# A change to a kernel

A Trainium2 kernel in Tile. Each change is traced through the code before it is run; then its result is given, and at the end why.

## The inputs

From the reference program:

~~~python
D_MODEL = 1024
BATCH = 1
SEQ = 512
DEPTH = 2
D_FF = 2816
NORM_EPS = 1e-6
FFN_RES_WEIGHT = 0.5
D_CONV = D_MODEL
CONV_WIDTH = 31
CONV_LN_EPS = 1e-5
MLA_HEADS = 8
Q_LORA = 512
KV_LORA = 256
QK_NOPE = 128
QK_ROPE = 64
V_HEAD = 128
ROPE_THETA = 10000.0
Q_BLOCK = 128
IN_COLS = 2 * D_CONV + Q_LORA + KV_LORA + QK_ROPE
OUT_COLS = D_CONV + MLA_HEADS * V_HEAD
RWKV_HEAD = 64
RWKV_HEADS = D_MODEL // RWKV_HEAD
DECAY_LORA = 64
AAA_LORA = 64
GATE_LORA = 128
RWKV_GN_EPS = 64e-5
N_SHIFT_MIX = 6
kernel_name = 'hybrid_conv_mla_rwkv7_macaron'
~~~

The reference program's inputs, by name, type and shape:

~~~text
x: float32 [1, 512, 1024]
positions: int32 [1, 512]
ffn_norm: float32 [2, 2, 1024]
ffn_w_gate: float32 [2, 2, 1024, 2816]
ffn_w_up: float32 [2, 2, 1024, 2816]
ffn_w_down: float32 [2, 2, 2816, 1024]
mix_norm_even: float32 [1, 1024]
w_in: float32 [1, 1024, 2880]
conv_w: float32 [1, 31, 1024]
conv_b: float32 [1, 1024]
conv_ln_g: float32 [1, 1024]
conv_ln_b: float32 [1, 1024]
q_norm: float32 [1, 512]
w_uq: float32 [1, 512, 1536]
kv_norm: float32 [1, 256]
w_ukv: float32 [1, 256, 2048]
w_out: float32 [1, 2048, 1024]
mix_norm_odd: float32 [1, 1024]
time_mu: float32 [1, 6, 1024]
w_r: float32 [1, 1024, 1024]
w_k: float32 [1, 1024, 1024]
w_v: float32 [1, 1024, 1024]
w_o: float32 [1, 1024, 1024]
w0: float32 [1, 1024]
w1: float32 [1, 1024, 64]
w2: float32 [1, 64, 1024]
a0: float32 [1, 1024]
a1: float32 [1, 1024, 64]
a2: float32 [1, 64, 1024]
g1: float32 [1, 1024, 128]
g2: float32 [1, 128, 1024]
k_k: float32 [1, 1024]
k_a: float32 [1, 1024]
r_k: float32 [1, 16, 64]
ln_x_g: float32 [1, 1024]
ln_x_b: float32 [1, 1024]
final_norm: float32 [1024]
~~~

## The kernel

This version passes the check below. Parts that the changes do not touch are left out, as marked.

~~~python
from contextlib import ExitStack, contextmanager
from itertools import zip_longest
import numpy as np
import concourse.bass as bass
import concourse.tile as tile
from concourse import mybir
from concourse.masks import make_identity
F32 = mybir.dt.float32
F32R = mybir.dt.float32r
I32 = mybir.dt.int32
AF = mybir.ActivationFunctionType
ALU = mybir.AluOpType
AX = mybir.AxisListType
P = 128
T = 512
# ... lines 16 to 20 left out
C = 64
NC = T // C
RAW, UNIT = 8, 4
DVE_CONV = 2
# ... lines 25 to 33 left out
ROWS = slice(0, 64), slice(64, P)
class Weights:
    def __init__(self, k, src, nblocks, name):
        self.k, self.src, self.n, self.name = k, src, nblocks, name
        self.q = self.loaded = 0
        self.raws, self.raw, self.hi, self.lo, self.home = [], None, None, None, k.wpool
    def load(self):
        k, q = self.k, self.loaded
        u, c, m = q // 16, q % 16, min(RAW, self.n - q)
        raw = k.wpool.tile([P, RAW * P], F32, tag="raw", name=f"{self.name}r{q}", bufs=k.nraw)
        k.nc.sync.dma_start(out=raw[:, : m * P], in_=self.src[u, :, c * P : (c + m) * P])
        self.raws.append(raw)
        self.loaded += m
    def next(self, n=1):
        k, nc, q = self.k, self.k.nc, self.q
        if q % RAW == 0:
            if self.loaded == q:
                self.load()
            self.raw = self.raws.pop(0)
        if q % UNIT == 0:
# ... lines 54 to 58 left out
            else:
                self.hi, self.lo = (k.tile(self.name + p, "xs", F32R) for p in "hl")
            nc.scalar.copy(out=self.hi[:, : m * P], in_=part)
            nc.vector.tensor_sub(self.lo[:, : m * P], part, self.hi[:, : m * P].bitcast(F32))
        self.q += n
        s = slice((q % UNIT) * P, (q % UNIT + n) * P)
        return self.hi[:, s], self.lo[:, s]
class Trunk:
    def __init__(self, tc, ctx, vecs):
# ... lines 68 to 70 left out
        self.dram = ctx.enter_context(tc.tile_pool(name="scratch", bufs=1, space=bass.MemoryType.DRAM))
# ... lines 72 to 78 left out
        nc.scalar.activation(out=self.mhalf, in_=self.ones[:, 0:8], func=AF.Copy, scale=-0.5)
        self.rest_mu = self.cpool.tile([P, 6 * KD], F32, name="rest_mu")
        nc.vector.tensor_scalar(out=self.rest_mu, in0=self.col("time_mu", 0, 6 * KD), scalar1=-1.0, scalar2=1.0, op0=ALU.mult, op1=ALU.add)
        self.x = [self.cpool.tile([P, T], F32, name=f"x{f}") for f in range(KD)]
# ... lines 83 to 85 left out
        self.xpool = ctx.enter_context(tc.tile_pool(name="operands", bufs=1))
    @contextmanager
    def phase(self, name, bufs, banks):
        self.bufs = bufs
        with self.tc.tile_pool(name=name, bufs=1, reuse_waits="tile") as self.apool:
# ... lines 91 to 93 left out
    def psum_banks(self, name, banks):
        self.banks = banks
        with self.tc.tile_pool(name=name + "_ps", bufs=1, space=bass.MemoryType.PSUM, reuse_waits="tile") as self.ps:
            yield
    def tile(self, name, tag="t", dt=F32, n=T):
        self.n += 1
        if tag == "xs":
            return self.xpool.tile([P, n], dt, tag=tag, name=f"{name}_{self.n}", bufs=16)
        return self.apool.tile([P, n], dt, tag=tag, name=f"{name}_{self.n}", bufs=self.bufs[tag])
# ... lines 103 to 105 left out
    def psum(self, name, tag="ps"):
        self.n += 1
        return self.ps.tile([P, T], F32, tag=tag, name=f"{name}_{self.n}", bufs=self.banks[tag])
    def col(self, name, k=0, n=1):
        part, c, _ = COLS[name]
        return self.vec[part][:, c + k : c + k + n]
# ... lines 112 to 122 left out
    def split(self, src, name, tag):
        hi, lo = self.tile(name + "h", tag, F32R), self.tile(name + "l", tag, F32R)
        self.nc.scalar.copy(out=hi, in_=src)
        self.nc.vector.tensor_sub(lo, src, hi.bitcast(F32))
        return hi, lo
    def sum_squares(self, tiles, tag="t"):
        nc = self.nc
        sqs = []
        for x in tiles:
# ... lines 132 to 135 left out
            sqs.append(sq)
        return sqs
    def token_mean(self, addends, count, tag="pt", eps=0.0):
        nc = self.nc
        ps = self.psum("tf", tag)
        for i, a in enumerate(addends):
# ... lines 142 to 156 left out
        ps = self.psum("bc", bank)
        nc.tensor.matmul(ps, lhsT=self.ones, rhs=dg, start=True, stop=True)
        return ps
    def await_norm(self, gain):
        self.n += 1
        self.gain, self.xs = gain, []
        self.squares = [self.cpool.tile([P, T], F32, tag="r", name=f"r{self.n}", bufs=2)]
    def finished(self, f):
        nc = self.nc
        g = self.col(self.gain, f)
        sq = self.tile("sq") if f else self.squares[0]
        self.xs.append((self.tile("xh", "xs", F32R), self.tile("xl", "xs", F32R)))
        hi, lo = self.xs[-1]
        def operand():
            nc.scalar.activation(out=hi, in_=self.x[f], func=AF.Copy, scale=g)
# ... lines 172 to 193 left out
    def dense_group(self, n, w, xs, tag="ps", between=None):
        out = [self.psum("grp", tag) for _ in range(n)]
        for k, x in enumerate(xs):
            for ps in out:
                self.product(ps, w.next(), x, k == 0, k == len(xs) - 1)
# ... lines 199 to 202 left out
    def ffn_body(self, name, gu, w_down, coming, gain, out, beside):
        nc = self.nc
        xs, beside = self.xs, iter(beside)
        dn = Weights(self, w_down, NJ * KD, name + "dn")
        first = self.dense_group(2 * FIRST, gu, xs, between=self.norm)
        r, rcol = self.squares[0], self.rcol
        hs, xt = [], []
        for j in range(NJ):
            if j < FIRST:
                ps = first[2 * j : 2 * j + 2]
            else:
                ps = [self.psum("g"), self.psum("u")]
                for p in ps:
                    self.dense(p, gu, xs)
# ... lines 217 to 222 left out
            hs.append(self.split(h, "h", "h"))
            if not coming and 0 <= j - FIRST < 8:
                xt.append(self.turned(*divmod(j - FIRST, 2)))
# ... lines 226 to 236 left out
    def rope_tables(self, pos):
# ... lines 238 to 243 left out
        nc.vector.tensor_scalar_mul(a, a, self.col("inv_freq"))
# ... lines 245 to 253 left out
        nc.scalar.activation(out=self.sin, in_=a, func=AF.Sin, scale=self.col("sign"))
        nc.scalar.activation(out=self.cos, in_=c, func=AF.Sin, scale=-1.0, bias=self.col("half_pi"))
    def rope(self, src, out):
        nc = self.nc
        sw, t = self.tile("sw"), self.tile("rt")
        nc.scalar.copy(out=sw[0:64, :], in_=src[64:128, :])
        nc.scalar.copy(out=sw[64:128, :], in_=src[0:64, :])
        nc.vector.tensor_mul(t, src, self.cos)
        nc.vector.tensor_mul(sw, sw, self.sin)
        nc.vector.tensor_add(out, t, sw)
    def latent(self, zs, gain, r, rcol):
# ... lines 265 to 274 left out
        for k, z in enumerate(zs):
            nc.vector.scalar_tensor_tensor(out=z, in0=z, scalar=self.col(gain, k), in1=rho, op0=ALU.mult, op1=ALU.mult)
            out.append(self.split(z, "lat", "a"))
        return out
    def dense(self, out, w, xs):
        for i, x in enumerate(xs):
            self.product(out, w.next(), x, i == 0, i == len(xs) - 1)
    def mixer(self, pos, *args):
        with self.phase("mixer", {"a": 16, "cx": 9, "cy": KD, "cv": KD + 1, "hp": 2, "p": 8, "t": 5, "ln": 3, "s1": 12}, {"ps": 3, "sc": 2, "pt": 2, "wo": 1}):
            self.load_vectors(self.apool, "mixer")
            self.rope_tables(pos)
            self.hd = self.dram.tile([KD - DVE_CONV, P, 2, T // 2 + 3], F32, name="hd")
            self.causal_mask()
            self.mixer_body(*args)
    def causal_mask(self):
        nc = self.nc
        self.mask = self.apool.tile([P, T], F32, tag="mask", name="mask", bufs=1)
        nc.gpsimd.memset(self.mask, 0.0)
        nc.gpsimd.affine_select(out=self.mask[:, T - P :], in_=self.mask[:, T - P :], pattern=[[-1, P]],
                                compare_op=ALU.is_ge, fill=-1e30, base=0, channel_multiplier=1)
    def shifted(self, c, pa, t):
        h = self.tile("hp", "hp", n=T + 6).rearrange("p (f u) -> p f u", f=2)
# ... lines 297 to 300 left out
    def conv_direct(self, c, h):
        nc = self.nc
        a, out = self.tile("ca", "cy"), self.tile("cv", "cv")
        nc.vector.tensor_scalar(out=a, in0=h, scalar1=self.col("conv_w", 31 * c + 30), scalar2=self.col("conv_d", c), op0=ALU.mult, op1=ALU.add)
        for s in range(1, 31):
            nc.vector.scalar_tensor_tensor(out=a[:, s:], in0=h[:, : T - s], scalar=self.col("conv_w", 31 * c + 30 - s), in1=a[:, s:],
                                           op0=ALU.mult, op1=ALU.add)
        nc.scalar.copy(out=out.rearrange("p (f u) -> p f u", f=2), in_=a.rearrange("p (u f) -> p f u", f=2))
        return out
    def conv_taps(self, c):
        nc = self.nc
        n, row = T // 2, T // 2 + 3
        ps, e = self.psum("cv", "pt"), self.tile("ce", "p")
        out = self.tile("cv", "cv")
        for half in range(2):
            part = slice(n * half, n * half + n)
            d = self.tile("cd", "cx")
            shape = [P, 16, 16, 2]
            nc.vector.tensor_mul(d.rearrange("p (m i f) -> p m i f", i=16, f=2),
                                 self.col("conv_t", 64 * (c - DVE_CONV) + 32 * half, 32).rearrange("p (m f) -> p m f", f=2).unsqueeze(2).to_broadcast(shape),
                                 self.col("diag", 0, 16).unsqueeze(1).unsqueeze(3).to_broadcast(shape))
            xs = []
            for i in range(4):
                if i % 2 == 0:
                    x = self.tile("cx", "cx")
                xs.append(x[:, n * (i % 2) : n * (i % 2) + n])
                src = self.hd[c - DVE_CONV, 64 * half + 16 * i : 64 * half + 16 * i + 16]
                nc.sync.dma_start(out=xs[i], in_=bass.AP(src.tensor, src.offset, [[row, 32], [1, 4], [1, n]]))
            for m in range(4):
                for i in range(4):
                    nc.tensor.matmul(ps[32 * i : 32 * i + 32, n * half + 4 * m : n * half + n], lhsT=d[:, 128 * i + 32 * m : 128 * i + 32 * m + 32],
                                     rhs=xs[i][:, : n - 4 * m], start=m == 0, stop=m == 3, skip_group_check=True)
            nc.scalar.activation(out=e[:, part], in_=ps[:, part], func=AF.Identity, bias=self.col("conv_b", 2 * c + half))
            nc.sync.dma_start(out=out[ROWS[half]], in_=e[:, part])
        return out
    def mixer_body(self, w_in, w_uq, w_uk, w_uv, w_out_attn, w_out_conv, coming):
        nc = self.nc
        scale = (128 + 64) ** -0.5
        xs = self.xs
        w = Weights(self, w_in, 23 * KD, "win")
        first = self.dense_group(3, w, xs, between=self.norm)
        r, rcol = self.squares[0], self.rcol
        cs, z = [], []
        def gated(c):
            ps = []
            for tag in ("ps", "sc"):
                ps.append(first.pop(0) if first else self.psum("cag", tag))
                if c > 1 or c == 1 and tag == "sc":
                    self.dense(ps[-1], w, xs)
            t = self.tile("gl")
            nc.vector.tensor_mul(t, ps[1], r)
            nc.scalar.activation(out=t, in_=t, func=AF.Tanh, scale=0.5)
# ... lines 353 to 355 left out
        for c in range(DVE_CONV):
            pa, t = gated(c)
            hc.append(self.tile("hc", "cy"))
            nc.vector.scalar_tensor_tensor(out=hc[c], in0=pa, scalar=0.5, in1=t, op0=ALU.mult, op1=ALU.mult)
        for i in range(6):
            ps = self.psum("lat")
            self.dense(ps, w, xs)
            z.append(self.tile("z", "cv"))
            nc.scalar.copy(out=z[i], in_=ps)
        ps = self.psum("kpe")
        self.dense(ps, w, xs)
# ... lines 367 to 370 left out
        for par in range(2):
            kpe.append(self.tile("kpe", "a"))
            nc.vector.tensor_scalar_mul(kpe[par], kr, self.col("parity", par))
        xq = self.latent(z[:4], "q_norm", r, rcol)
        xkv = self.latent(z[4:], "kv_norm", r, rcol)
        for c in range(DVE_CONV, KD):
            self.shifted(c, *gated(c))
            if c > DVE_CONV:
                cs.append(self.conv_taps(c - 1))
        cs.append(self.conv_taps(KD - 1))
# ... lines 381 to 384 left out
        for g in range(2):
            wb = [wv.next(4) for _ in range(2)]
            for b in range(4):
# ... lines 388 to 395 left out
                nc.scalar.copy(out=v[b][g], in_=ps)
        wq, wk = Weights(self, w_uq, 12 * 4, "wuq"), Weights(self, w_uk, 16, "wuk")
        def queries(h):
# ... lines 399 to 407 left out
            qn, kn = self.tile("qn", "xs"), self.tile("kn", "xs")
            nc.scalar.copy(out=qn, in_=psq)
            nc.scalar.copy(out=kn, in_=psk)
            return qn, kn, qpe
        def scores(h, qn, kn, qpe):
            out = []
            for i in range(4):
                n, q = (i + 1) * P, slice(i * P, (i + 1) * P)
# ... lines 416 to 420 left out
                nc.vector.tensor_tensor_reduce(out=p[:, :n], in0=ps[:, :n], in1=self.mask[:, T - n :], scale=-scale,
                                               scalar=3e38, op0=ALU.add, op1=ALU.min, accum_out=low)
                nc.scalar.activation(out=p[:, :n], in_=p[:, :n], func=AF.Exp, scale=-1.0, bias=low, accum_out=den)
                nc.vector.reciprocal(den, den)
                nc.vector.tensor_scalar_mul(p[:, :n], p[:, :n], den)
                out.append(p)
            return out
        def values(h, probs):
            po = self.psum("o")
            for i, p in enumerate(probs):
                n, q = (i + 1) * P, slice(i * P, (i + 1) * P)
# ... lines 432 to 435 left out
                nc.scalar.copy(out=pT[:, :n], in_=pt[:, :n])
# ... lines 437 to 439 left out
            return self.split(po, "o", "xs")
# ... lines 441 to 443 left out
        for h in range(8):
# ... lines 445 to 447 left out
            os.append(values(h, probs))
# ... lines 449 to 456 left out
    def close(self, w, xs, groups, tag, old=None):
        f = 0
        for n in groups:
            for ps in self.dense_group(n, w, xs, tag):
# ... lines 461 to 463 left out
    def conv_out(self, cs, w_out):
# ... lines 465 to 471 left out
            nc.vector.tensor_sub(a, a, mu)
        rs = self.spread_psum(self.inv_root(self.token_mean(self.sum_squares(cs, "ln"), D, "wo", 1e-5)), "ln", "wo")
        ys = []
        for c, a in enumerate(cs):
            nc.vector.scalar_tensor_tensor(out=a, in0=a, scalar=self.col("conv_ln_g", c), in1=rs, op0=ALU.mult, op1=ALU.mult)
            y, hi, lo = self.tile("cy", "hp", n=T + 6)[:, :T], self.tile("cyh", "cv", F32R), self.tile("cyl", "cy", F32R)
            nc.scalar.activation(out=y.rearrange("p (u f) -> p f u", f=2), in_=a.rearrange("p (f u) -> p f u", f=2), func=AF.Silu,
                                 bias=self.col("conv_ln_b", c))
            nc.vector.tensor_copy(hi, y)
            nc.vector.tensor_sub(lo, y, hi.bitcast(F32))
            ys.append((hi, lo))
        yield
        wo = Weights(self, w_out, KD * KD, "woc")
        for f in range(KD):
            ps = self.psum("wo", "wo")
            self.dense(ps, wo, ys)
            nc.vector.tensor_add(self.x[f], self.x[f], ps)
            yield
    def time_mix(self, src, coming):
        bufs = {"t": 13, "s": 6, "mx": 2, "q": 4, "so0": 2, "so1": 2, "m": 3, "hidh": 1, "hidl": 1}
        with self.phase("rwkv", bufs, {"ps": 2, "xy": 4, "pt": 2}):
            self.load_vectors(self.apool, "rwkv")
            self.recur(*self.time_mix_inputs(src), coming)
    def keep(self, name, dt=F32, n=T):
        return self.apool.tile([P, n], dt, tag=name, name=name, bufs=1)
    def time_mix_inputs(self, src):
        nc = self.nc
        def derived(name, src, mul, add):
            out = self.keep(name, n=src.shape[1])
            nc.vector.tensor_scalar(out=out, in0=src, scalar1=mul, scalar2=add, op0=ALU.mult, op1=ALU.add)
            return out
        self.half_w0 = derived("half_w0", self.col("w0", 0, KD), 0.5, 0.0)
        self.half_a0 = derived("half_a0", self.col("a0", 0, KD), 0.5, 0.0)
        self.half_ka = derived("half_ka", self.col("k_a", 0, KD), 0.5, 0.0)
        self.rest_ka = derived("rest_ka", self.col("k_a", 0, KD), -0.5, 1.0)
        self.neg_kk = derived("neg_kk", self.col("k_k", 0, KD), -1.0, 0.0)
        self.resets = self.apool.tile([P, T], F32, tag="resets", name="resets", bufs=1)
        nc.gpsimd.memset(self.resets, 1.0)
        nc.gpsimd.memset(self.resets[:, ::C], 0.0)
        self.zero = self.keep("zero", n=2)
        nc.gpsimd.memset(self.zero, 0.0)
# ... lines 513 to 519 stand in the diff
        spill = self.dram.tile([KD, P, T], F32, name="spill")
        for k in range(KD):
            self.nc.sync.dma_start(out=spill[k], in_=self.x[k])
        hid, hg = self.lora_hidden(src["w_lora1"])
        xn = self.x
        w = {n: Weights(self, src[n], m, n) for n, m in
             (("w_r", 64), ("w_k", 64), ("w_v", 64), ("w_o", 64), ("w_g2", 8))}
        high = self.tc.high_priority
        self.yall = self.early_tile("ys", F32).rearrange("p (f t) -> p f t", f=KD)
        self.ys = [self.yall[:, f] for f in range(KD)]
        uv = self.keep("uv", n=KD * 2 * T).rearrange("p (f t) -> p f t", f=KD)
        self.pb, self.uv = uv, uv.rearrange("p f (c j v) -> p f c j v", c=NC, j=2)
        k, r, v = (self.project(xn, m, w[n], PROJ_GROUPS[n]) for m, n in ((2, "w_k"), (0, "w_r"), (3, "w_v")))
        raw, *wa = (self.tile("wa", "q", dt, n=KD * P) for dt in (F32, F32R, F32R))
# ... lines 534 to 540 stand in the diff
                vectors.append(self.decays(f, [t[:, f * P : (f + 1) * P] for t in wa], hid))
                if f:
                    self.chunk_vectors(f - 1, *vectors[f - 1])
        with high():
            self.chunk_vectors(7, *vectors[7])
        for f in range(KD):
            ps = next(r)
            with high():
                self.readout(f, self.receptance(f, ps, self.tile("ro", "s")))
            if f in (0, 4):
                self.solve(f // 4)
        for f in range(KD):
            ps = next(v)
            with high():
                self.values(f, ps)
                if f in (3, 5):
                    self.merge(f // 5)
        return hg, w, spill
    def gates(self, hg, w):
        nc = self.nc
        self.gate = []
# ... lines 562 to 570 stand in the diff
        old = []
        for k in range(KD):
            old.append(self.tile("xo"))
            self.nc.sync.dma_start(out=old[k], in_=spill[k])
        gated = gated + [self.split(self.ys[f], "yo", "xs") for f in range(4, KD)]
        self.await_norm(*coming)
        self.close(w, gated, RWKV_GROUPS, "xy", old)
    def split_early(self, f):
        return self.split_late(f, self.tile("yoh", "xs", F32R), self.tile("yol", "xs", F32R), slice(0, T - P))
    def split_late(self, f, hi, lo, ts=slice(T - P, T)):
        self.nc.scalar.copy(out=hi[:, ts], in_=self.ys[f][:, ts])
        self.nc.vector.tensor_sub(lo[:, ts], self.ys[f][:, ts], hi[:, ts].bitcast(F32))
        return hi, lo
    def project(self, xn, m, w, groups):
        xs = []
        for n in groups:
            out = [self.psum("pr", "xy") for _ in range(n)]
            for k in range(KD):
                if len(xs) <= k:
                    xs.append(self.mix_tile(xn, m, k))
                for ps in out:
                    self.product(ps, w.next(), xs[k], k == 0, k == KD - 1)
            yield from out
    def mix_tile(self, xn, i, k):
        c = KD * i + k
        nc = self.nc
        hi, lo = (self.tile(n, "xs", F32R) for n in ("xmh", "xml"))
        t = self.tile("mx", "mx")
        nc.scalar.activation(out=t, in_=xn[k], func=AF.Copy, scale=self.rest_mu[:, c : c + 1])
        nc.vector.scalar_tensor_tensor(out=t[:, 1:], in0=xn[k][:, : T - 1], scalar=self.col("time_mu", c), in1=t[:, 1:],
                                       op0=ALU.mult, op1=ALU.add)
        nc.scalar.copy(out=hi, in_=t)
        nc.vector.tensor_sub(lo, t, hi.bitcast(F32))
        return hi, lo
    def decays(self, f, w, hid):
        nc = self.nc
        pw, pa = self.psum("w", "xy"), self.psum("a", "xy")
        for n, (wp, hp) in enumerate(((0, 0), (0, 1), (1, 0))):
            for ps, q in zip((pw, pa), ROWS):
                nc.tensor.matmul(ps, lhsT=w[wp][q], rhs=hid[hp][q], start=n == 0, stop=n == 2)
        k = self.ys[f]
        s, a, gate, nkk = (self.tile(n) for n in ("s", "a", "gate", "nkk"))
        nc.scalar.activation(out=s, in_=pw, func=AF.Tanh, scale=0.5, bias=self.half_w0[:, f : f + 1])
        nc.scalar.activation(out=a, in_=pa, func=AF.Tanh, scale=0.5, bias=self.half_a0[:, f : f + 1])
        nc.vector.tensor_scalar(out=s, in0=s, scalar1=0.5, scalar2=0.5, op0=ALU.mult, op1=ALU.add)
        nc.vector.tensor_tensor_scan(out=s, data0=self.resets, data1=s, initial=0.0, op0=ALU.mult, op1=ALU.add)
        nc.scalar.activation(out=nkk, in_=k, func=AF.Copy, scale=self.neg_kk[:, f : f + 1])
        nc.scalar.activation(out=gate, in_=a, func=AF.Identity, scale=self.half_ka[:, f : f + 1], bias=self.rest_ka[:, f : f + 1])
        nc.vector.tensor_mul(k, k, gate)
        nc.scalar.activation(out=gate, in_=nkk, func=AF.Square)
        n = self.small("nk", 8)
        nc.vector.tensor_scalar_max(n, self.head_sums(gate), 1e-24)
        nc.gpsimd.tensor_tensor(out=n, in0=n, in1=self.mhalf, op=ALU.pow)
        return s, a, gate, nkk, n
    def chunk_vectors(self, f, c, a, e, nkk, n):
        nc = self.nc
        g, i = f // 4, f % 4
        pd, be = self.pb[:, f, :T], self.pb[:, f, T:]
        nc.scalar.activation(out=pd, in_=c, func=AF.Exp, scale=-DECAY)
        nc.scalar.activation(out=c, in_=c, func=AF.Exp, scale=DECAY)
        nc.gpsimd.tensor_copy(self.pc[:, f, :], pd[:, C - 1 :: C])
        nc.scalar.copy(out=e.rearrange("p (h v) -> p h v", v=64), in_=n.unsqueeze(2).to_broadcast([P, 8, 64]))
        inv = self.psum("sp", "pt")
        for b in range(4):
            nc.tensor.transpose(inv[:, b * P : (b + 1) * P], e[:, b * P : (b + 1) * P], self.ident)
        nc.vector.tensor_mul(nkk, nkk, inv)
        nc.vector.scalar_tensor_tensor(out=a, in0=a, scalar=1.0, in1=nkk, op0=ALU.add, op1=ALU.mult)
        nc.vector.scalar_tensor_tensor(out=be, in0=a, scalar=-0.5, in1=c, op0=ALU.mult, op1=ALU.mult)
        al, pv = (t.rearrange("p (c t) -> p c t", c=NC) for t in (nkk, pd))
        nc.vector.tensor_mul(al[:, :, 1:], al[:, :, 1:], pv[:, :, : C - 1])
        nc.vector.tensor_mul(c, c, self.ys[f])
        self.by_chunk(self.ard[:, f // 2, :, f % 2, 0], nkk)
        for j in range(2):
            r = ROWS[j]
            self.by_chunk(self.kbd[:, g, r, i, j], c[r])
# ... lines 646 to 652 stand in the diff
        nc.vector.tensor_mul(ro, pr, self.pb[:, f, :T])
        return ro
    def readout(self, f, ro):
        nc = self.nc
        self.by_chunk(self.ard[:, f // 2, :, f % 2, 1], ro)
        eb = self.tile("eb", "s")
        nc.vector.tensor_mul(eb.rearrange("p (c t) -> p c t", c=NC), self.chunk_products(self.pb[:, f, T:], ro).rearrange("p (c t) -> p c t", c=NC),
                             self.col("mask", C, C).unsqueeze(1).to_broadcast([P, NC, C]))
        self.by_chunk(self.ebd[:, f // 4, :, f % 4], eb)
    def by_chunk(self, out, t):
        self.nc.sync.dma_start(out=out.rearrange("c p t -> p c t"), in_=t.rearrange("p (c t) -> p c t", c=out.shape[0]))
    def chunk_products(self, a, b):
        ps = self.psum("ab")
        for c in range(NC):
            t = slice(c * C, c * C + C)
            for j in range(2):
                self.nc.tensor.matmul(ps[ROWS[1 - j], t], lhsT=a[ROWS[j], t], rhs=b[ROWS[j], t], start=True, stop=True)
        return ps
    def solve(self, g):
        nc = self.nc
        lt = self.tile("ls", "q", n=1024).rearrange("p (s t) -> p s t", s=32)
        tt = self.tile("ts", "q", n=1024).rearrange("p (s t) -> p s t", s=32)
        for h in range(2):
            s = slice(32 * h, 32 * h + 32)
            self.nc.sync.dma_start(out=lt[64 * h : 64 * h + 64], in_=self.ld[g][s, :, :, :, s].rearrange("s j i c t -> (j i c) s t"))
        nc.gpsimd.memset(tt, 0.0)
        nc.gpsimd.memset(tt.rearrange("p s t -> p (s t)")[:, ::33], 1.0)
        for j in range(31):
            shape = [P, j + 1, 31 - j]
            o = self.tile("so", f"so{g}", n=256)[:, : (j + 1) * (31 - j)].rearrange("p (s t) -> p s t", s=j + 1)
# ... lines 683 to 723 stand in the diff
        for j in range(2):
            nc.gpsimd.memset(uv[ROWS[1 - j], :, j], 0.0)
        vf = self.tile("vf")
        nc.scalar.copy(out=vf, in_=pv)
        ps = self.psum("vt")
        for c in range(NC):
            for j in range(2):
                h = slice(64 * j, 64 * j + 64)
                nc.tensor.matmul(ps[h, c * 64 : c * 64 + 64], lhsT=vf[:, c * C : c * C + C], rhs=self.col("center", 64 * j, 64),
                                 start=True, stop=True)
        for j in range(2):
            h = slice(64 * j, 64 * j + 64)
            nc.scalar.copy(out=uv[h, :, j], in_=ps[h].rearrange("p (c v) -> p c v", c=NC))
        ps = self.psum("bo", "pt")
        nc.tensor.matmul(ps, lhsT=self.col("same", 0, P), rhs=self.ys[f], start=True, stop=True)
        y = self.ys[f]
        nc.vector.tensor_mul(y, vf, ps)
    def head_sums(self, x):
        ps = self.psum("hs")
        for b in range(4):
            self.nc.tensor.matmul(ps[:, 2 * b : 2 * b + 2], lhsT=x[:, b * P : (b + 1) * P], rhs=self.col("same", 0, P)[:, ::64],
                                  start=True, stop=True)
        return ps[:, 0:8]
    def early_tile(self, name, dt):
        return self.early.tile([P, KD * T], dt, tag="early", name=name, bufs=1)
    def lora_load(self, w_lora, h):
        raw = self.wpool.tile([P, RAW * P], F32, tag="raw", name=f"wl1_{h}", bufs=self.nraw)
        self.nc.sync.dma_start(out=raw, in_=w_lora[:, h])
        return raw
    def lora_rows(self, wm, raw, k, shift):
        nc = self.nc
        w = raw[:, (k % 4) * 256 : (k % 4 + 1) * 256]
        wh, wl = wm[:, :256], wm[:, 256:]
        for i, cols in ((1, slice(0, 64)), (4, slice(64, P)), (5, slice(P, 256))):
            c = KD * i + k
            m = self.col("time_mu", c) if shift else self.rest_mu[:, c : c + 1]
            nc.scalar.activation(out=wh[:, cols], in_=w[:, cols], func=AF.Copy, scale=m)
            nc.vector.scalar_tensor_tensor(out=wl[:, cols], in0=w[:, cols], scalar=m, in1=wh[:, cols].bitcast(F32),
                                           op0=ALU.mult, op1=ALU.subtract)
    def lora_early(self, w_lora):
# ... lines 764 to 766 left out
        for k in range(EARLY):
            for shift in range(2):
                self.lora_rows(self.wm[:, (2 * k + shift) * T : (2 * k + shift + 1) * T], raw, k, shift)
            yield
    def lora_hidden(self, w_lora):
# ... lines 772 to 774 left out
        for k in range(KD):
            if k >= EARLY and raw is None:
                raw = self.lora_load(w_lora, 1)
            for shift in range(2):
                if k < EARLY:
                    wm = self.wm[:, (2 * k + shift) * T : (2 * k + shift + 1) * T]
                else:
                    wm = self.wpool.tile([P, UNIT * P], F32R, tag=("whi", "wlo")[shift], name=f"wm{k}{shift}", bufs=self.nsplit)
                    self.lora_rows(wm, raw, k, shift)
                wh, wl = wm[:, :256], wm[:, 256:]
                for n in range(2):
                    q = slice(P * n, P * n + P)
                    self.product(hs[2 * n + shift], (wh[:, q], wl[:, q]), self.xs[k], k == 0, k == KD - 1)
            if k == 0:
                with self.tc.high_priority():
                    self.norm()
        r = self.squares[0]
        xn = self.x
        for k in range(KD):
            nc.vector.scalar_tensor_tensor(out=xn[k], in0=self.x[k], scalar=self.col("mix_norm_odd", k), in1=r, op0=ALU.mult, op1=ALU.mult)
        t = self.tile("hid")
        hid, gate = ([self.keep(n + p, F32R) for p in "hl"] for n in ("hid", "hg"))
        def combine(t, cur, prev):
            before = self.tile("hp")
            nc.vector.tensor_mul(t, cur, r)
            nc.vector.tensor_mul(before, prev, r)
            nc.vector.tensor_add(t[:, 1:], t[:, 1:], before[:, : T - 1])
        combine(t, *hs[:2])
        nc.scalar.activation(out=t[0:64], in_=t[0:64], func=AF.Tanh)
        nc.scalar.copy(out=hid[0], in_=t)
        nc.vector.tensor_sub(hid[1], t, hid[0].bitcast(F32))
        t = self.tile("hg")
        combine(t, *hs[2:])
        nc.scalar.activation(out=t, in_=t, func=AF.Tanh, scale=0.5)
        nc.vector.tensor_scalar(out=t, in0=t, scalar1=0.5, scalar2=0.5, op0=ALU.mult, op1=ALU.add)
        nc.scalar.copy(out=gate[0], in_=t)
        nc.vector.tensor_sub(gate[1], t, gate[0].bitcast(F32))
        return hid, gate
    def recur(self, hg, w, spill, coming):
        nc = self.nc
        lo, hi = ROWS
        pairs = [(i, j, ROWS[j], ROWS[1 - j]) for i in range(4) for j in range(2)]
        states = [[self.x[2 * n + b].rearrange("p (i j v) -> p i j v", i=4, j=2) for b in range(2)] for n in range(2)]
        for s in states:
# ... lines 819 to 834 stand in the diff
            kb = self.tile("kb", "s").rearrange("p (i j t) -> p i j t", i=4, j=2)
            self.nc.sync.dma_start(out=kb, in_=self.kbd[c, b])
            if c % 2 == 0:
                load(c // 2, b)
            ar, eb = loaded[b]
            now = slice(C * (c % 2), C * (c % 2) + C)
            ps = self.psum("bt")
            for i in range(4):
                nc.tensor.transpose(ps[:, i * P : i * P + P], kb[:, i].rearrange("p j t -> p (j t)"), self.ident)
            bt = self.tile("bt")
            nc.scalar.copy(out=bt, in_=ps)
            ps = self.psum("G")
            for i, j, r, x in pairs:
                nc.tensor.matmul(ps[r, P * i : P * i + P], lhsT=kb[r, i, j], rhs=ar[i // 2][r, i % 2, :, now], start=True, stop=True)
            m = half(self.tile("m", "m", n=256))
            ps = ps.rearrange("p (i t) -> p i t", i=4)
            def mask(r, part):
                return self.col("mask", C * part, C)[r].unsqueeze(1).to_broadcast([r.stop - r.start, 4, C])
            nc.vector.tensor_mul(m, ps[:, :, 0:C], mask(slice(0, P), 0))
            for j in range(2):
                nc.scalar.copy(out=kb[ROWS[1 - j], :, j], in_=eb[ROWS[1 - j], :, now])
                nc.vector.tensor_mul(kb[ROWS[j], :, j], ps[ROWS[j], :, C:], mask(ROWS[j], 1))
            xy = self.psum("xy", "xy")
            for i in range(4):
                nc.tensor.matmul(xy[lo, P * i : P * i + P], lhsT=m[:, i], rhs=self.uv[:, 4 * b + i, c].rearrange("p j v -> p (j v)"),
                                 start=i == 0, stop=False, skip_group_check=True)
# ... lines 861 to 869 stand in the diff
            if c % 2 == 0:
                ys[b] = self.tile("y", "mx" if c % 4 == 0 else ("hidh", "hidl")[b])
            xv = xy.rearrange("p (i j v) -> p i j v", i=4, j=2)
            if c:
                for i in range(4):
                    for j in range(2):
                        nc.tensor.matmul(xy[ROWS[j], P * i : P * i + P], lhsT=ar[i // 2][:, i % 2, j],
                                         rhs=old[:, i].rearrange("p j v -> p (j v)"), start=False, stop=False, skip_group_check=True)
            for j in range(2):
                nc.scalar.copy(out=half(xp, ROWS[1 - j]), in_=xv[lo, :, j])
# ... lines 880 to 886 stand in the diff
            yield
            if c < NC - 1:
                ds = self.psum("ds", "pt")
                for i, j, r, x in pairs:
                    nc.tensor.matmul(ds[r, 64 * i : 64 * i + 64], lhsT=bt[:, P * i + 64 * j : P * i + 64 * j + 64], rhs=self.uv[:, 4 * b + i, c, j],
                                     start=True, stop=True)
                for j in range(2):
                    r, s = ROWS[j], new[ROWS[j], :, j]
                    inc = half(ds, r)
                    if c:
                        nc.vector.tensor_add(s, inc, old[r, :, j])
                        inc = s
                    nc.vector.tensor_mul(s, inc, self.pc[r, fs, c : c + 1].to_broadcast([64, 4, 64]))
                yield
            for i, j, r, x in pairs:
                nc.tensor.matmul(xv[hi, i, j], lhsT=kb[:, i, j], rhs=self.uv[:, 4 * b + i, c, j], start=False, stop=True,
                                 skip_group_check=True)
            nc.scalar.copy(out=ys[b][ROWS[c % 2]], in_=xy[hi])
        def group_norm(b):
            y, sq, n = ys[b], self.tile("ysq"), self.small("gn", 8)
            nc.scalar.activation(out=sq, in_=y, func=AF.Square)
            nc.vector.tensor_reduce(out=n, in_=sq.rearrange("p (h v) -> p h v", h=8), axis=AX.X, op=ALU.add)
            nc.vector.tensor_scalar(out=n, in0=n, scalar1=1.0 / 64, scalar2=64e-5, op0=ALU.mult, op1=ALU.add)
            nc.gpsimd.tensor_tensor(out=n, in0=n, in1=self.mhalf, op=ALU.pow)
            y = y.rearrange("p (h v) -> p h v", h=8)
            nc.vector.tensor_mul(y, y, n.unsqueeze(2).to_broadcast([P, 8, 64]))
            normed[b] = ys[b]
        def turn(p, b):
            yt, y = self.psum("yt", "pt"), normed[b]
            for i in range(4):
# ... lines 917 to 924 stand in the diff
        for c in range(NC - 1):
            ready.update({(c + 1, b): before(c + 1, b) for b in range(2)})
            for _ in zip_longest(*(chain(c, b, *ready.pop((c, b))) for b in range(2))):
                pass
            for b in range(2):
                if c % 2:
                    group_norm(b)
                elif c:
                    turn(c // 2 - 1, b)
        gated = [self.split_early(f) for f in range(4)]
        for _ in zip_longest(*(chain(NC - 1, b, *ready.pop((NC - 1, b))) for b in range(2))):
            pass
        with self.tc.high_priority():
            group_norm(0)
            turn(NC // 2 - 1, 0)
            for f in range(4):
                self.split_late(f, *gated[f])
        group_norm(1)
        turn(NC // 2 - 1, 1)
        self.time_mix_output(gated, w["w_o"], spill, coming)
    def turned(self, b, h):
        ps, out = self.psum("xt", "pt"), self.tile("xt", "xt")
        for i in range(4):
            self.nc.tensor.transpose(ps[:, i * P : (i + 1) * P], self.x[4 * h + i][:, b * P : (b + 1) * P], self.ident)
        self.nc.scalar.copy(out=out, in_=ps)
        return out
    def final(self, dn, hs, xt, rcol, gain, out):
        nc = self.nc
        gains = self.x[:2]
        for h in range(2):
            nc.sync.dma_start(out=gains[h], in_=gain[h * T : (h + 1) * T].partition_broadcast(P))
        half_r = self.small("hr")
        nc.vector.tensor_scalar_mul(half_r, rcol, 0.5)
        acc = [[self.psum("d", "ps" if b < 3 else "pt") for _ in range(2)] for b in range(4)]
        def add(j, b, h, w):
            x = [a[:, b * P : (b + 1) * P] for a in hs[j]]
            self.product(acc[b][h], x, w, j == 0, j == NJ - 1)
        for j in range(NJ - ENDING):
            for h in range(2):
                w = dn.next(4)
                for b in range(4):
                    add(j, b, h, w)
        ws = []
        for j in range(NJ - ENDING, NJ):
            for h in range(2):
                dn.home = self.xpool if len(ws) < 8 else dn.k.wpool
                ws.append(dn.next(4))
        for b in range(4):
            ss, ys = self.small("ss", 2), []
            for h in range(2):
# ... lines 975 to 980 left out
                ys.append(y)
# ... lines 982 to 986 left out
            nc.scalar.activation(out=ys[1], in_=ys[1], func=AF.Copy, scale=n)
            for h in range(2):
                nc.sync.dma_start(out=out[b * P : (b + 1) * P, h * T : (h + 1) * T], in_=ys[h])
def trunk(tc, ins, out):
    with ExitStack() as ctx:
# ... lines 992 to 996 left out
        with tc.tile_pool(name="early", bufs=1) as k.early:
# ... lines 998 to 1001 left out
PARTS = {
# ... lines 1003 to 1005 left out
    "rwkv": [("w0", KD), ("a0", KD), ("k_k", KD), ("k_a", KD), ("r_k", KD),
             ("ln_x_g", KD), ("ln_x_b", KD), ("mask", P), ("center", P), ("same", P)],
}
def _col_layout():
    n = 0
    for part, names in PARTS.items():
# ... lines 1012 to 1015 left out
        PARTS[part] = slice(start, n)
    return n
NCOLS = _col_layout()
def pack_vectors(inp):
    v = np.zeros((P, NCOLS), np.float32)
    def put(name, rows):
        a = np.asarray(rows, np.float32)
        v[:, COLS[name][2] : COLS[name][2] + a.shape[1]] = a
    def channels(name, a):
        put(name, np.asarray(a).reshape(-1, P).T)
# ... lines 1026 to 1034 left out
    put("conv_w", np.asarray(inp["conv_w"][0]).T.reshape(KD, P, 31)[:DVE_CONV].transpose(1, 0, 2).reshape(P, -1))
    put("conv_d", np.asarray(inp["conv_b"][0]).reshape(KD, P).T[:, :DVE_CONV])
    i = np.arange(P)
    put("diag", i[:, None] // 8 == np.arange(16)[None, :])
    put("conv_b", np.asarray(inp["conv_b"][0]).reshape(2 * KD, 64).T.repeat(2, 0))
    for name in ("mix_norm_odd", "w0", "a0", "k_k", "k_a", "r_k", "ln_x_g", "ln_x_b"):
# ... lines 1041 to 1043 left out
    s, t = p[:, None] % C, np.arange(C)[None, :]
    put("mask", np.concatenate([s < t, s <= t], 1))
    same = p[:, None] // 64 == p[None, :] // 64
# ... lines 1047 to 1054 left out
def pack_blocks(blocks):
    out = np.zeros((-(-len(blocks) // 16), P, 2048), np.float32)
    for q, b in enumerate(blocks):
# ... lines 1058 to 1063 left out
        yield from ((k, o) for k in range(nk) for o in outputs[n : n + size])
        n += size
def pack_weights(inp):
# ... lines 1067 to 1085 left out
    for pair in range(4):
        a, b = 2 * pair * 192, (2 * pair + 1) * 192
        cols.append(np.concatenate([a + 128 + half, b + 128 + half, a + 160 + half, b + 160 + half]))
# ... lines 1089 to 1108 left out
def kernel(**inputs):
# ... lines 1110 to 1116 left out
    arrays["x"] = np.ascontiguousarray(inp["x"][0].T.reshape(KD, P, T).transpose(1, 0, 2))
    nc = bacc.Bacc("TRN2", target_bir_lowering=False, num_devices=1)
    ins = {k: nc.dram_tensor(k, a.shape, mybir.dt.from_np(a.dtype), kind="ExternalInput").ap() for k, a in arrays.items()}
    out = nc.dram_tensor("out", (T, D), F32, kind="ExternalOutput").ap()
# ... lines 1121 to 1123 left out
    return np.ascontiguousarray(r.results[0]["out"]).reshape(1, T, D)
~~~

## The check

Each version is built for the chip and then run in the instruction-level simulator with its race detector on. The run must end, and the outputs must be finite and agree with the reference within bounds. A version can fail by a data race, a semaphore race, a deadlock, NaN or inf, wrong values, a read of memory that it has not written, or a refusal by the build. The simulator fills memory that was never written with NaN and refuses most reads of bytes that still belong to an earlier tile. Tile gives a tile its slot at its first write; tiles of one tag take their slots in the order in which the code first writes them, while other ready work may be reordered; a deadlock over slots is found when the kernel is built. The race detector takes semaphore waits and drains, with what follows from them, as order. Queue order serves between TensorE's matmuls and transposes, except in the row-tile case below; on another engine it does not order a compute instruction's write after an earlier compute instruction's read, whatever the distance. It also counts as data races, when nothing orders them, two engines on one PSUM bank and 32-partition quadrant, reads included; two matmuls from different row tiles of one tiling mode into one bank and quadrant; and two Pool instructions in which different Q7 cores both read or both write the same 16 partitions, the cores being counted from each operand's start partition. A wait on an engine's compute instruction covers its earlier compute instructions. Most reads of SBUF or PSUM bytes last written under another tensor's name are refused, padding included.

## Change 1, to the kernel above

~~~diff
--- before.py
+++ after.py
@@ -513,7 +513,7 @@
         self.pc = self.keep("pc", n=KD * NC).rearrange("p (f c) -> p f c", f=KD)
         self.kbd = self.dram.tile([NC, 2, P, 4, 2, C], F32, name="kbd")
         self.ard = self.dram.tile([NC // 2, 4, P, 2, 2, 2 * C], F32, name="ard")
-        self.ebd, self.ud = (self.dram.tile([NC // 2, 2, P, 4, 2 * C], F32, name=n) for n in ("ebd", "ud"))
+        self.ebd = self.dram.tile([NC // 2, 2, P, 4, 2 * C], F32, name="ebd")
         self.ld = [self.dram.tile([C, 2, 4, NC, C], F32, name=f"ld{g}") for g in range(2)]
         self.td = [self.dram.tile([P, 32, 32], F32, name=f"td{g}") for g in range(2)]
         self.tnd = [self.dram.tile([64, 32, 32], F32, name=f"tnd{g}") for g in range(2)]
@@ -534,7 +534,7 @@
         self.nc.sync.dma_start(out=raw, in_=src["w_wa"])
         nc.scalar.copy(out=wa[0], in_=raw)
         nc.vector.tensor_sub(wa[1], raw, wa[0].bitcast(F32))
-        vectors = []
+        vectors, self.inverse = [], []
         for f in range(KD):
             nc.scalar.copy(out=self.ys[f], in_=next(k))
             with high():
@@ -562,9 +562,8 @@
         for f in range(KD):
             ps = self.psum("g2", "xy")
             self.product(ps, w.next(), hg, True, True)
-            if f % 2 == 0:
-                self.gate.append(self.tile("gate", "q", n=2 * T).rearrange("p (f t) -> p f t", f=2))
-            nc.scalar.activation(out=self.gate[f // 2][:, f % 2], in_=ps, func=AF.Copy, scale=self.col("ln_x_g", f))
+            self.gate.append(self.x[4 + f] if f < 4 else self.tile("gate", "xs"))
+            nc.scalar.activation(out=self.gate[f], in_=ps, func=AF.Copy, scale=self.col("ln_x_g", f))
             nc.vector.scalar_tensor_tensor(out=self.ys[f], in0=self.ys[f], scalar=self.col("ln_x_b", f), in1=ps, op0=ALU.add, op1=ALU.mult)
     def time_mix_output(self, gated, w, spill, coming):
         nc = self.nc
@@ -646,7 +645,7 @@
             self.by_chunk(self.kbd[:, g, r, i, 1 - j], be[r])
         nc.scalar.copy(out=a, in_=self.chunk_products(be, nkk))
         for j in range(2):
-            self.nc.sync.dma_start(out=self.ld[g][:, j, i], in_=a[ROWS[1 - j]].rearrange("p (c t) -> p c t", c=NC))
+            self.nc.sync.dma_start(out=self.ld[g][:, j, i], in_=a[ROWS[j]].rearrange("p (c t) -> p c t", c=NC))
     def receptance(self, f, pr, ro):
         nc = self.nc
         nc.vector.scalar_tensor_tensor(out=self.ys[f], in0=pr, scalar=self.col("r_k", f), in1=self.ys[f], op0=ALU.mult, op1=ALU.mult)
@@ -683,41 +682,42 @@
             nc.vector.tensor_mul(o, lt[:, j : j + 1, j + 1 :].to_broadcast(shape), tt[:, : j + 1, j : j + 1].to_broadcast(shape))
             nc.vector.tensor_add(tt[:, : j + 1, j + 1 :], tt[:, : j + 1, j + 1 :], o)
         self.nc.sync.dma_start(out=self.td[g], in_=tt)
-        for h in range(4):
-            t = slice(8 * h, 8 * h + 8)
-            tn = self.tile("tn", f"so{g}", n=256).rearrange("p (t s) -> p t s", s=32)
+        for h in range(2):
+            t = slice(16 * h, 16 * h + 16)
+            tn = self.tile("tn").rearrange("p (t s) -> p t s", s=32)
             nc.scalar.copy(out=tn[0:64], in_=tt[0:64, :, t].rearrange("p s t -> p t s"))
             self.nc.sync.dma_start(out=self.tnd[g][:, t], in_=tn[0:64])
     def merge(self, g):
         nc = self.nc
+        lq, tq, uq, zq = (self.tile(n).rearrange("p (x t) -> p x t", t=32) for n in ("lq", "tq", "uq", "zq"))
+        for n in range(4):
+            self.nc.sync.dma_start(out=lq[32 * n : 32 * n + 32], in_=self.ld[g][0:32].rearrange("s j i c t -> s (j i c) t")[:, n::4, 32:64])
+        td, tnd = self.td[g][64], self.tnd[g][0]
+        for out, src in ((tq, tnd), (uq, td)):
+            self.nc.sync.dma_start(out=out, in_=bass.AP(src.tensor, src.offset, [[32, P], [4096, 16], [1, 32]]))
         us = [self.tile("u", "q", n=2 * T).rearrange("p (x t) -> p x t", t=C) for _ in range(2)]
         for n, u in enumerate(us):
             nc.gpsimd.memset(u, 0.0)
             for j in range(2):
                 for h in range(2):
                     s, x = slice(32 * h, 32 * h + 32), 64 * h + 32 * j + 16 * n
-                    self.nc.sync.dma_start(out=u[ROWS[1 - j]][s, :, s], in_=self.td[g][x : x + 16].rearrange("x s t -> s x t"))
-        lq, tq, uq, zq = (self.tile(n).rearrange("p (x t) -> p x t", t=32) for n in ("lq", "tq", "uq", "zq"))
-        for n in range(4):
-            q, x = slice(32 * n, 32 * n + 32), slice(16 * n, 16 * n + 16)
-            self.nc.sync.dma_start(out=lq[q], in_=self.ld[g][0:32].rearrange("s j i c t -> s (j i c) t")[:, x, 32:64])
-            self.nc.sync.dma_start(out=tq[q], in_=self.tnd[g][x].rearrange("x t s -> t x s"))
-            self.nc.sync.dma_start(out=uq[q], in_=self.td[g][64 + 16 * n : 80 + 16 * n].rearrange("x s t -> s x t"))
+                    self.nc.sync.dma_start(out=u[ROWS[j]][s, :, s], in_=self.td[g][x : x + 16].rearrange("x s t -> s x t"))
         ps = self.psum("z")
         for x in range(16):
             for n in range(4):
                 q = slice(32 * n, 32 * n + 32)
                 nc.tensor.matmul(ps[q, 32 * x : 32 * x + 32], lhsT=lq[q, x], rhs=tq[q, x], start=True, stop=True)
         nc.scalar.copy(out=zq.rearrange("p x t -> p (x t)"), in_=ps)
-        for n in range(4):
-            q, j = slice(32 * n, 32 * n + 32), n // 2
-            rows = slice(64 - 64 * j, 96 - 64 * j)
+        for n, u in enumerate(us):
             ps = self.psum("u", "pt")
-            for x in range(16):
-                nc.tensor.matmul(ps[rows, 32 * x : 32 * x + 32], lhsT=zq[q, x], rhs=uq[q, x], start=True, stop=True)
-            nc.scalar.copy(out=us[n % 2][rows, :, 32:64], in_=ps[rows].rearrange("p (x t) -> p x t", t=32))
-        for i in range(4):
-            self.by_chunk(self.ud[:, g, :, i], us[i // 2][:, NC * (i % 2) : NC * (i % 2) + NC].rearrange("p c t -> p (c t)"))
+            for m in range(16):
+                for j in range(2):
+                    q, x = slice(m % 4 * 32, m % 4 * 32 + 32), 8 * j + 4 * n + m // 4
+                    nc.tensor.matmul(ps[64 * j : 64 * j + 32, 32 * m : 32 * m + 32], lhsT=zq[q, x], rhs=uq[q, x], start=True, stop=True)
+            for j in range(2):
+                rows = slice(64 * j, 64 * j + 32)
+                nc.scalar.copy(out=u[rows, :, 32:64], in_=ps[rows].rearrange("p (x t) -> p x t", t=32))
+        self.inverse.append(us)
     def values(self, f, pv):
         nc = self.nc
         uv = self.uv[:, f]
@@ -819,16 +819,13 @@
             for b in range(2):
                 for j in range(2):
                     nc.gpsimd.memset(s[b][ROWS[j], :, 1 - j], 0.0)
-        loaded, inverse = [None, None], [None, None]
+        loaded = [None, None]
         def load(p, b):
             ar = [self.tile("ar", "xs").rearrange("p (i j t) -> p i j t", i=2, j=2) for _ in range(2)]
             eb = self.tile("ebt", "xs").rearrange("p (i t) -> p i t", i=4)
             for t, src in ((ar[0], self.ard[p, 2 * b]), (ar[1], self.ard[p, 2 * b + 1]), (eb, self.ebd[p, b])):
                 self.nc.sync.dma_start(out=t, in_=src)
             loaded[b] = ar, eb
-        def load_inverse(p, b):
-            inverse[b] = self.tile("ut", "xs").rearrange("p (i t) -> p i t", i=4)
-            self.nc.sync.dma_start(out=inverse[b], in_=self.ud[p, b])
         def half(t, r=slice(0, P)):
             return t[r, 0:256].rearrange("p (i v) -> p i v", i=4)
         def before(c, b):
@@ -861,9 +858,7 @@
             nc.tensor.matmul(xy[hi, 0:2], lhsT=m[:, 0], rhs=self.zero, start=True, stop=False, skip_group_check=True)
             return [a[:, :, :, now] for a in ar], kb, bt, xy
         def chain(c, b, ar, kb, bt, xy):
-            if c % 2 == 0:
-                load_inverse(c // 2, b)
-            u = inverse[b][:, :, C * (c % 2) : C * (c % 2) + C]
+            us = self.inverse[b]
             old, new = (states[(c + n) % 2][b] for n in range(2))
             fs = slice(4 * b, 4 * b + 4)
             xp = self.tile("xp")
@@ -880,7 +875,7 @@
             yield
             tx = self.psum("tx", "pt")
             for i, j, r, x in pairs:
-                nc.tensor.matmul(tx[x, 64 * i : 64 * i + 64], lhsT=u[x, i], rhs=xp[x, 64 * i : 64 * i + 64], start=True, stop=True)
+                nc.tensor.matmul(tx[x, 64 * i : 64 * i + 64], lhsT=us[i // 2][x, NC * (i % 2) + c], rhs=xp[x, 64 * i : 64 * i + 64], start=True, stop=True)
             for j in range(2):
                 x = ROWS[1 - j]
                 nc.scalar.copy(out=self.uv[x, fs, c, j], in_=half(tx, x))
@@ -917,8 +912,8 @@
                 nc.tensor.transpose(yt[:, i * P : i * P + P], y[:, i * P : i * P + P], self.ident)
             yt, g = (t.rearrange("p (i t) -> p i t", i=4) for t in (yt, self.tile("gy")))
             fs, ts = slice(4 * b, 4 * b + 4), slice(p * P, p * P + P)
-            for i in range(2):
-                nc.vector.tensor_mul(g[:, 2 * i : 2 * i + 2], yt[:, 2 * i : 2 * i + 2], self.gate[2 * b + i][:, :, ts])
+            for i in range(4):
+                nc.vector.tensor_mul(g[:, i], yt[:, i], self.gate[4 * b + i][:, ts])
             nc.vector.tensor_add(self.yall[:, fs, ts], self.yall[:, fs, ts], g)
         ready, ys, normed = {(0, b): before(0, b) for b in range(2)}, [None, None], [None, None]
         self.gates(hg, w["w_g2"])
~~~

### Trace

1. Hunks in order.
- DRAM tile `ud` is dropped.
- `self.inverse` becomes an empty list.
- `gates`: the gate tiles move from tag "q" (4 tiles) to `self.x[4..7]` and four "xs" tiles.
- `chunk_vectors`: the `ld` store reads `a[ROWS[j]]` instead of `a[ROWS[1 - j]]`.
- `solve`: `tn` becomes 2 tiles of tag "t", 16 columns each.
- `merge`: new access patterns for `lq`, `tq`, `uq`. Rows of `u` change from `ROWS[1 - j]` to `ROWS[j]`. The second matmul loop is rebuilt into 2 PSUM tiles of tag "pt". `us` ("q") is kept in SBUF and not stored to `ud`.
- `recur`: `load_inverse` is removed.
- `chain`: `us = self.inverse[b]`, and `tx` takes `lhsT=us[i // 2][x, NC * (i % 2) + c]`.
- `turn`: 4 multiplies by `self.gate[4 * b + i][:, ts]`.

2. Head swap in `ld`. `chunk_products` writes `ps[ROWS[1 - j], t]` from head j, so `a[ROWS[j]]` holds head 1-j. Now `ld[g][:, j]` holds head 1-j. `u[ROWS[j]]` is filled from `td` index `32 * j`, so rows `ROWS[j]` hold head 1-j. `tx` reads `us[..][x]` with `x = ROWS[1 - j]`, which holds head j, the head that `xp` has at `ROWS[1 - j]`. The two swaps cancel.

3. `solve`. `tn` is [P, 16, 32], 512 floats, exactly one tile of T. h=0 covers t 0..15 and h=1 covers t 16..31, so all of `tnd[g]` is written. Only `tn[0:64]` is written and read.

4. New gathers. System index is s = 32j + 8i + c, range 0..63.
- `lq[32n + row, x]` takes system n + 4x through `n::4`.
- `tq` uses `[[32, P], [4096, 16], [1, 32]]` on `tnd`, with 1024 floats per system. Partition p gives offset 32p, which is system p//32 and row p%32. Step x adds 4 systems, so the system is 4x + n, matching `lq`.
- The last element is 127·32 + 15·4096 + 31 = 65535, inside `tnd`'s 65536 floats.
- `uq` starts at `td[g][64]`, offset 65536, and ends at 131071, the last of 128·1024. Both are in bounds and written by `solve(g)`.
- Were these hand-built reads left untracked? They keep `src.tensor`, and Tile tracks dependencies by the tile's access history, so each read follows the store to that tile.

5. Values of the second loop. `us[n][ROWS[j]]` holds systems 32j + 16n + m. The loop uses quadrant m%4 and x = 8j + 4n + m//4, which is system 4x + m%4 = 32j + 16n + m. Check n=1, j=1, m=15: x=15, quadrant 3, system 63. The output goes to rows 64j..64j+31, columns 32m, and is copied to `u[rows, :, 32:64]`. In `chain`, slot 8(i%2) + c of `us[i // 2]` is system 32j + 8i + c. The arithmetic agrees.

6. PSUM placement of the second loop. `ps = self.psum("u", "pt")` is [128, 512] fp32, 2 KiB per partition, one bank. The Trainium skill, TensorE: Matmul & The Clock Gate, says the row tile comes from the operands' start partition and the column tile from the output's start partition. Each matmul has K=32, M=32. Trips for n=0:
- m=0, j=0: row 0, output quadrant 0, columns 0..31.
- m=0, j=1: row 0, quadrant 2.
- m=1, j=0: row 32, quadrant 0, columns 32..63.
- m=1, j=1: row 32, quadrant 2.
- m=6, j=0: row 64, quadrant 0.
- m=15, j=1: row 96, quadrant 2.

Do different row tiles write one bank and quadrant? Yes: m=0 and m=1 at j=0 both write quadrant 0 of this bank, from row tiles 0 and 32, in the same 32×32 mode.

7. Is there an order between them? All operands of both matmuls come from `zq` and `uq`. The first matmul already waits for the `zq` copy and the `uq` load, so the later ones need no further wait. They write disjoint columns, and Tile gives two TensorE instructions queue order only. The check does not accept queue order across row tiles. The Trainium skill, PSUM — Partial Sum Buffer, states that different row tiles cannot access one bank at the same time, that software must synchronise them, and that disjoint addresses in one bank and quadrant still collide. The old loop took a fresh `ps` per n, with q fixed, so each bank saw one row tile. The "z" loop writes `ps[q]` from operands at `q`, one quadrant per row tile. The new loop is a race on every schedule, first in `merge(0)` after `values(3)`.

8. Slots of "q", bufs 4. First writes in order: `raw`, `wa[0]`, `wa[1]`, `lt0`, then `tt0`, `lt1`, `tt1`, and `us` twice per merge.
- `tt0` takes the slot of `raw`, freed by the `tensor_sub`.
- `lt1` and `tt1` take the `wa` slots, freed after `decays(7)`.
- The four `us` tiles take the slots of `lt0`, `tt0`, `lt1` and `tt1`, each freed when its solve stores finish.
- They live to the end, and no later "q" tile is printed now that the gates have left. Four tiles sit in four slots with no cycle.

9. Slots of "xs", 16. The four gates live until the last `turn`.
- Before the last chain, `split_early` holds 8 tiles and `load(3, b)` holds 6, written earlier. With the gates that is 4 + 8 + 6 = 18.
- The `eb` tiles are last read in `before(7, b)`, which frees 2 and leaves 16.
- During c=5, `load(3)` needs 6 slots while pair 2 still holds 4 `ar`: 4 + 4 + 6 = 14.
- In the output, `split(ys[4..7])` needs 8 more after the `ar` tiles and gates are freed: 16.
- `finished` then needs further tiles while `close` reads `gated`. The group sizes are left out, and this count is unchanged by the diff.

The count fits with no margin, so a slot deadlock is not shown.

10. `self.x[4..7]` as gates. States use `x[0..3]` (`2 * n + b`). The spill and the `mix_tile` reads come before the write in `gates`, and Tile orders the write after those reads on the tile. `close` rewrites `x[f]` after the last `turn` has read it. Each gate is written whole before its first read.

11. Tag "t", 13 slots. It gains 2 short-lived `tn` per solve. `lq`, `tq`, `uq`, `zq` were already "t" tiles. Each `tn` is freed by its own store and waits on nothing later. Tag `so{g}` keeps its 256-float size.

12. `tx` in `chain`. Operands start at `x`, and the output is `tx[x]`, so row tile 64 writes partitions 64..127 and row tile 0 writes 0..63. The quadrants differ. The lower-left blocks of `u` are the zeros from `memset`.

13. Weighing. Index mapping, bounds and slot counts close, with "xs" full at 16 as the small remaining chance of a build deadlock. The fault of steps 6 and 7 is certain on every schedule: four row tiles write quadrants 0 and 2 of one "pt" bank with queue order alone. The forecast is a PSUM bank race in `merge(0)`, met before any output is compared.

Verdict before the run: it fails with a data race (chance of passing: 5 in 100).

### Result

The version failed with a data race.

~~~text
PsumBankConflict: PSUM bank conflict (core 0): PE WRITE(u_1433_13591) and the earlier PE WRITE(u_1433_13591) both use PSUM bank 6, partitions 0-31, and nothing orders them: the earlier instruction is PE instruction #7504 and engine PE is only synchronized with PE instructions through #7498. PSUM collision: two Tensor Engine matmuls from different row tiles (stationary operands at SBUF partitions 0 and 32, tiling mode 32x32) write the same PSUM bank quadrant (partitions 0-31 and 0-31) without ordering. The PE array runs different row tiles of one tiling mode concurrently; on trn2 this is NRT error 1004 (PSUM_COLLISION) at 4 or more fp32 columns per matmul and silently wrong sums at 1-2 columns.
Prior Instruction I-13592 :  PE Matmult wait:S[Activation_49]>=1114 out=[dt.float32@u_1433_13591_set:[[512, 32], [1, 32]]] in=[dt.float32@uq_1428_13505_set:[[512, 32], [1, 32]], dt.float32@zq_1429_13506_set:[[512, 32], [1, 32]]] start_tensor_calc=True stop_tensor_calc=True tile_size=(32, 32) tile_position=(0, 0) 
Current Instruction I-13594 :  PE Matmult out=[dt.float32@u_1433_13591_set+32:[[512, 32], [1, 32]]] in=[dt.float32@uq_1428_13505_set+16384:[[512, 32], [1, 32]], dt.float32@zq_1429_13506_set+16384:[[512, 32], [1, 32]]] start_tensor_calc=True stop_tensor_calc=True tile_size=(32, 32) tile_position=(32, 0) 
~~~

## Trying a fix

Steps 6 and 7 found this fault. I-13592 and I-13594 are `m` = 0 and 1 at `j` = 0: stationary operands at partitions 0 and 32, both writing partitions 0-31 of bank 6. Each bank needs one row tile, so `ps` is now taken per operand quadrant.

~~~diff
--- before.py
+++ after.py
@@ -709,13 +709,14 @@
                 nc.tensor.matmul(ps[q, 32 * x : 32 * x + 32], lhsT=lq[q, x], rhs=tq[q, x], start=True, stop=True)
         nc.scalar.copy(out=zq.rearrange("p x t -> p (x t)"), in_=ps)
-        for n, u in enumerate(us):
+        for m in range(4):
+            q = slice(32 * m, 32 * m + 32)
             ps = self.psum("u", "pt")
-            for m in range(16):
-                for j in range(2):
-                    q, x = slice(m % 4 * 32, m % 4 * 32 + 32), 8 * j + 4 * n + m // 4
-                    nc.tensor.matmul(ps[64 * j : 64 * j + 32, 32 * m : 32 * m + 32], lhsT=zq[q, x], rhs=uq[q, x], start=True, stop=True)
+            for x in range(16):
+                rows, t = slice(x // 8 * 64, x // 8 * 64 + 32), x % 8 * 32
+                nc.tensor.matmul(ps[rows, t : t + 32], lhsT=zq[q, x], rhs=uq[q, x], start=True, stop=True)
             for j in range(2):
                 rows = slice(64 * j, 64 * j + 32)
-                nc.scalar.copy(out=u[rows, :, 32:64], in_=ps[rows].rearrange("p (x t) -> p x t", t=32))
+                for n, u in enumerate(us):
+                    nc.scalar.copy(out=u[rows, m::4, 32:64], in_=ps[rows, P * n : P * n + P].rearrange("p (x t) -> p x t", t=32))
         self.inverse.append(us)
     def values(self, f, pv):
~~~

Each "pt" tile now sees one row tile, and a reused bank waits for the copies that read it. System 4x + m lands in `us[n]` slot m + 4(x % 4), as before. Four tiles of "pt" per merge, as in the old loop, fit its rotation of 2. The race stopped the first run early, so the full "xs" count and the later values of `recur` remain untested; that is the main risk. Chance of passing: 80 in 100.

The patched version passed the check.

The run confirms the cure: the race is gone and the outputs agree; the patched version was not run on a chip. "Each bank needs one row tile" is too strict: the "z" loop puts four row tiles in one bank, each in its own quadrant. The gathers and `self.inverse` stay. Given up are the two-tile packing and four wide copies per merge: it is now four "pt" tiles and sixteen narrower copies (four `m`, two `j`, two `n`). The try was wrong to call the "xs" count untested: a deadlock over slots is found when the kernel is built, and the first version had built before its race was met. The printed "z" and `tx` loops need no mending.

## Why change 1 failed

The rule that decides is in the Trainium skill, PSUM — Partial Sum Buffer, and the message agrees with it: TensorE writes from different row tiles of one tiling mode into one bank and quadrant collide unless software orders them. Before the change, each `ps` of this loop served a single fixed `q`, and a reused "pt" bank waited for the copy that read it.

A chip would be harmed too: at this many fp32 columns per matmul that page gives error 1004 (not run on a chip).

The trace in hindsight. The forecast was right, and steps 6 and 7 decided it. That the race fell in `merge(0)` is likely; the message does not give g. Step 7 is false in "each bank saw one row tile": "pt" has 2 banks and the old loop took 4 tiles, so banks were reused; each tile saw one row tile. Step 8 is wrong that `lt0` and `lt1` are freed when the solve stores finish: no store reads `lt`, whose last reader is the final `tensor_mul` of its solve; the slot count stands. Step 9 left group sizes open; the kernel built, which settles the "xs" deadlock doubt. Step 4 assumed that Tile tracks the hand-built `bass.AP` reads; the patched version keeps that line and passed. The trace named no second fault, and the run of the patched version showed none.

To carry over. When a change regroups small matmuls into a shared PSUM tile, list for each the operands' start partition and the output's bank and quadrant. Two different start partitions of one tiling mode on one bank and quadrant need separate PSUM tiles, or a wait or an explicit drain, even with disjoint columns.
